# A change to a kernel

A Trainium2 kernel in raw Bass. Each change is traced through the code before it is run; then its result is given, and at the end why.

## The inputs

From the reference program:

~~~python
D_MODEL = 1024
BATCH = 1
SEQ = 256
DEPTH = 1
CHUNK = 64
SG_BLOCK = 128
A_WIDTH = 1024
A_GROUPS = 8
A_GROUP_DIM = A_WIDTH // A_GROUPS
B_WIDTH = 1024
B_GROUPS = 8
CONV_WIDTH = 3
D_FF = 4 * D_MODEL
N_BRANCHES = 2
EPS = 1e-6
IN_COLS = 2 * A_WIDTH + 3 * B_WIDTH + N_BRANCHES * D_MODEL
DEPTH_2 = 2
Q_BLOCK = 128
ROPE_THETA = 500000.0
NORM_EPS = 1e-6
N_MIXERS = 2
DA_HEADS = 8
DA_HEAD_DIM = D_MODEL // (2 * DA_HEADS)
DA_ROT = DA_HEAD_DIM // 4
MLA_HEADS = 16
MLA_Q_RANK = 384
MLA_KV_RANK = 256
MLA_NOPE = 64
MLA_ROPE = 32
MLA_V = 64
FFN_HIDDEN = 2816
N_DA_LAYERS = (DEPTH_2 + N_MIXERS - 1) // N_MIXERS
N_MLA_LAYERS = DEPTH_2 // N_MIXERS
_drawn_inputs = setup_inputs
def setup_inputs(seed=0):
    out = dict(first_inputs(seed))
    for name, value in second_inputs(seed + 1).items():
        if name != "x":
            out[name + "_2"] = value
    return out
def setup_inputs(seed=0):
    import zlib
    import numpy as np
    out = dict(_drawn_inputs(seed))
    spreads = {}
    factors = {'b_gate': 8.0,
     'attn_norm_g_2': 5.714,
     'ffn_norm_g_2': 7.228,
     'da_lam_q1_2': 8.0,
     'da_lam_k1_2': 3.233,
     'da_lam_q2_2': 2.768,
     'da_subln_g_2': 7.923,
     'mla_q_norm_g_2': 25.026,
     'mla_kv_norm_g_2': 30.852,
     'ffn_conv_b_2': 6.789,
     'final_norm_g_2': 32.211}
    for name, (base, spread) in spreads.items():
        noise = np.random.default_rng([zlib.crc32(name.encode()), seed]).standard_normal(out[name].shape)
        drawn = base * np.exp(spread * noise) if base else spread * noise
        out[name] = __import__('jax').numpy.asarray(drawn.astype(out[name].dtype))
    for name, factor in factors.items():
        out[name] = (out[name] * factor).astype(out[name].dtype)
    return out
~~~

## The kernel

This version passes the check below. Parts that the changes do not touch are left out, as marked.

~~~python
from contextlib import ExitStack
import concourse.bass as bass
from concourse import mybir
import numpy as np
ALU = mybir.AluOpType
ACT = mybir.ActivationFunctionType
AX = mybir.AxisListType
F32 = mybir.dt.float32
F32R = mybir.dt.float32r
P = 128
SEQ = 256
TT = SEQ // P
# ... lines 13 to 19 left out
FFN = 2816
FB = FFN // P
# ... lines 22 to 28 left out
RING = 4
# ... lines 30 to 42 left out
CONV_ROWS = 2 * FB
# ... lines 44 to 51 left out
N_WO = N_DA + 12
N_FFN0 = N_WO + 4
N_MLA = N_FFN0 + 2 * FB
N_UKV = N_MLA + 3
N_UQ = N_UKV + 2
N_WO2 = N_UQ + 8
N_FFN1 = N_WO2 + 4
N_END = N_FFN1 + 2 * FB
PLAIN = [n for n in range(N_END) if n < N_FF or N_MLA <= n < N_UKV or N_UQ <= n < N_FFN1]
def bank_of(n):
    if n in (N_WO2 + 1, N_WO2 + 3):
        return (n + 2) % RING
    return n % 2 if N_UQ <= n < N_WO2 else n % RING
# ... lines 65 to 67 left out
def is_down(m):
    return m in (2 * FB - 4, 2 * FB - 2) or (m >= 3 and m % 2 == 1 and m != 2 * FB - 5)
def up_chunk(j):
    return j if j < 3 else 2 * j - 2
def down_chunk(j, units):
    return 2 * j + 3 if j < units - 2 else units + j
def chunk_words(n):
    n0 = gated_stage(n)
    if n0 is not None:
        return D if is_down(n - n0) else KT * PAIR
    if n == N_MLA:
# ... lines 79 to 82 left out
def gated_stage(n):
    return next((n0 for n0 in (N_FFN0, N_FFN1) if n0 <= n < n0 + 2 * FB), None)
def raw_slot(n):
    n0 = gated_stage(n)
    return n % RAW if n0 is None else n % RAW + RAW * ((n - n0) % 4 // 2)
def loads(n):
    n0 = gated_stage(n)
    if N_UQ <= n < N_WO2:
        return 4
    return 2 if n0 is not None and not is_down(n - n0) else 1
def landed_count(n):
    return 16 * sum(loads(m) for m in range(N_MIX, n + 1) if raw_slot(m) == raw_slot(n))
def landed_per_pass(n):
    return 16 * (RING // RAW if gated_stage(n) is None else loads(n))
# ... lines 97 to 150 left out
def build(nc, a, out):
    ctx = ExitStack()
    with ctx:
# ... lines 154 to 158 left out
        whl = sb("whl", [P, RING, 2, SLOT], F32R)
# ... lines 160 to 234 left out
        py, px = psum[:, 4], psum[:, 5]
        pxs = psum[:, 5:7].rearrange("p c a b -> p c (a b)")
        landed = [sem(f"landed{s}") for s in range(2 * RAW)]
        hi_ready = sem("hi_ready")
        lo_ready = sem("lo_ready")
        chunk_used = sem("chunk_used")
        bank_free = [sem(f"bank_free{b}") for b in range(RING)]
# ... lines 242 to 308 left out
        def late_z(l, j, units):
            return int(l > 0 and isinstance(j, int) and j >= units - 2)
# ... lines 311 to 316 left out
        def _(sp):
# ... lines 318 to 331 left out
            def slot_free(n, i=0):
                if not isinstance(i, int):
                    sp.wait_ge(lo_ready, i * RING + (n - (RAW if gated_stage(n) is None else 2 * RAW) + 1))
                elif raw_before(n) is not None:
                    sp.wait_ge(lo_ready, raw_before(n) + 1)
                if n == N_FFN0 + RAW:
                    sp.wait_ge(chunk_used, N_WO + 2)
                if n == N_FFN1 + RAW:
# ... lines 340 to 350 left out
            def load_mix(s, i=0):
                first = (IN_CG, IN_XS, IN_BG, IN_U)[s]
                src = w_in[:, :, bass.ds(i * PAIR + first, PAIR)]
                if isinstance(i, int) and s < RAW:
                    sp.wait_ge(lo_ready, s + 1)
# ... lines 356 to 383 left out
            with sp.Fori(1, 4) as i:
# ... lines 385 to 387 left out
            with sp.Fori(0, 4) as i:
# ... lines 389 to 395 left out
            def load_ffn(n0, units, load_up, load_down):
                for j in range(3):
                    load_up(n0 + j, j)
                with sp.Fori(0, units // 2 - 2) as i:
# ... lines 400 to 403 left out
                if gated_stage(n0) is None:
                    load_down(n0 + 2 * units - 5, units - 4)
                    load_up(n0 + 2 * units - 4, units - 1)
                else:
                    load_up(n0 + 2 * units - 5, units - 1)
                    load_down(n0 + 2 * units - 4, units - 4)
                for j in range(units - 3, units):
                    load_down(n0 + down_chunk(j, units), j)
# ... lines 412 to 435 left out
            for l, n0 in ((0, N_FFN0), (1, N_FFN1)):
                if l == 1:
                    load(N_MLA, w_mla[:, :, 2 * PAIR:])
                    load(N_MLA + 1, w_mla[:, :, PAIR:2 * PAIR])
                    load(N_MLA + 2, w_mla[:, :, 0:PAIR])
# ... lines 441 to 447 left out
                load_ffn(n0, FB, lambda n, j, i=0: load_gated_up(w_up, n, j, i),
                         lambda n, j, i=0: load(n, w_down[:, bass.ds(j, 1), :], i))
            sp.wait_ge(chunk_used, N_FFN1)
# ... lines 451 to 458 left out
        def _(pe):
            mm = nc.tensor.matmul
            def weight(n, part, cols, kt, c0, m):
                return whl[:, n % RING, part, kt * cols + c0:kt * cols + c0 + m]
# ... lines 463 to 474 left out
            def take(n, i=0):
                pe.wait_ge(lo_ready, i * RING + (n + 1))
                if not (isinstance(i, int) and uses(n) + i == 0):
# ... lines 478 to 542 left out
            def v_rows(n):
                order = [(t, at) for t in range(TT) for at in range(KT // 2)]
                for t, at in order:
# ... lines 546 to 548 left out
                    if t == 0 and at == KT // 4:
                        pe.wait_ge(lo_ready, n + 1)
# ... lines 551 to 594 left out
            with pe.Fori(1, 4) as i:
                mixer(i)
            with pe.Fori(0, 4) as i:
# ... lines 598 to 609 left out
            def ffn(l, n0, units, kts, k):
                f = ffs[l]
                def up_unit(j, m, q, i=0, first=None):
                    n = n0 + m
                    pe.wait_ge(lo_ready, i * RING + (n + 1))
                    if not (isinstance(j, int) and j < 2):
# ... lines 616 to 638 left out
                def down_tokens(j, m, q, i=0):
                    n = n0 + m
                    pe.wait_ge(lo_ready, i * RING + (n + 1))
                    pe.wait_ge(f["z_ready"], j + 1)
                    end = isinstance(j, int) and j == units - 1
                    z = zT[:, q, late_z(l, j, units), :, :]
# ... lines 645 to 651 left out
                def down_unit(j, m, q, i=0):
# ... lines 653 to 655 left out
                    pe.wait_ge(lo_ready, i * RING + (n + 1))
                    pe.wait_ge(f["z_ready"], j + 1)
                    begin = isinstance(j, int) and j == 0
                    end = isinstance(j, int) and j == units - 1
                    for blk in range(KT):
                        for kt in range(kts):
                            z = zT[:, q, kt + late_z(l, j, units), :, :]
# ... lines 663 to 679 left out
                with pe.Fori(1, units // 2 - 2) as i:
# ... lines 681 to 684 left out
                if l == 0:
                    down_unit(units - 4, 2 * units - 5, 0)
                    up_unit(units - 1, 2 * units - 4, 1)
                else:
                    up_unit(units - 1, 2 * units - 5, 1)
                    down_unit(units - 4, 2 * units - 4, 0)
                for j in range(units - 3, units):
                    down_unit(j, down_chunk(j, units), j % 2)
# ... lines 693 to 702 left out
            def rows(step, h, ts=range(TT), ats=range(KT // 2), by_tile=False):
# ... lines 704 to 707 left out
                for t, at in order:
                    kt = h * (KT // 2) + at
                    if t == 0 and at == 0:
                        pe.wait_ge(lo_ready, n + 1)
# ... lines 712 to 775 left out
            def wo(c, kts):
                n = N_WO + 2 * (kts[0] // 4) + c // 2
                pe.wait_ge(lo_ready, n + 1)
# ... lines 779 to 866 left out
            ffn(1, N_FFN0, FB, 1, FFN0)
            project(N_MLA, hT, cols=160, blocks=((0, P), (64, HEAD)), first=h_tile(MLA))
            mean(MLA)
            project(N_MLA + 1, hT)
            project(N_MLA + 2, hT)
# ... lines 872 to 877 left out
            pe.wait_ge(bank_free[N_MLA % RING], uses(N_MLA) + 1)
# ... lines 879 to 891 left out
            def value_rows(c, t):
                n = N_UKV + c
                if c == 0:
                    pe.wait_ge(ffs[1]["up_read"], FB)
                else:
                    pe.wait_ge(v_read, t + 1)
                for kt in range(2):
                    w_hi, w_lo = [whl[:, n % RING, part, kt * D:(kt + 1) * D].rearrange(
# ... lines 900 to 903 left out
            pe.wait_ge(lo_ready, N_UKV + 1)
            for b in range(RING):
# ... lines 906 to 913 left out
            pe.wait_ge(lo_ready, N_UKV + 2)
# ... lines 915 to 918 left out
            pe.wait_ge(lo_ready, N_UQ + 1)
# ... lines 920 to 993 left out
            ffn(2, N_FFN1, FB, 1, FFN1)
        @block.scalar
        def _(act):
            step = Steps(act, act_step)
            fn = nc.scalar.activation
            def split_hi(n, i=0):
                if isinstance(i, int):
                    n, i = n + i * RING, 0
                if n >= N_END:
                    return
                slot, w = n % RING, chunk_words(n)
                act.wait_ge(landed[raw_slot(n)], i * landed_per_pass(n) + landed_count(n))
                if not (isinstance(i, int) and n + i * RING < RING):
                    act.wait_ge(chunk_used, i * RING + (n - RING + 1))
                fn(whl[:, slot, 0, 0:w], landing(n)[:, 0:w], ACT.Copy).then_inc(hi_ready, 1)
# ... lines 1009 to 1024 left out
            def split_hi_half(n, half):
                act.wait_ge((half_landed if half == 0 else rest_landed)[n], 16)
                cols = slice(half * SLOT // 2, (half + 1) * SLOT // 2)
                fn(whl[:, n, 0, cols], landing(n)[:, cols], ACT.Copy).then_inc(half_hi if half == 0 else hi_ready, 1)
# ... lines 1029 to 1040 left out
            def free_wait(n, i=0):
                act.wait_ge(chunk_used, i * RING + (n + 1))
# ... lines 1043 to 1087 left out
            def mixer(i):
# ... lines 1089 to 1091 left out
                if not (isinstance(i, int) and i == 0):
# ... lines 1093 to 1100 left out
                if not (isinstance(i, int) and i == 0):
# ... lines 1102 to 1129 left out
            def ffn(l, n0, units, k, gain=None):
                f = ffs[l]
                conv = lambda tap, b, j: vcol[:, bass.ds(j + (conv_col(l - 1, tap) + FB * b), 1)]
                def unit(j, m, i=0, ahead=None):
                    q = j % 2 if isinstance(j, int) else (m // 2 + 1) % 2
                    if ahead is None:
                        ahead = (m + 3, m + 4) if l == 0 else (m + 4, m + 5)
                    def split(k):
                        if k < len(ahead):
                            split_hi(n0 + ahead[k], i)
                    if l in WIDE:
                        act.wait_ge(chunk_used, i * RING + (n0 + m + 1))
# ... lines 1142 to 1145 left out
                    else:
                        last = isinstance(j, int) and j == units - 1
# ... lines 1148 to 1156 left out
                    late = late_z(l, j, units)
                    if m > 1 and not late:
                        act.wait_ge(chunk_used, i * RING + (n0 + m + 2))
# ... lines 1160 to 1170 left out
                unit(0, 0, ahead=(3,) if l == 0 else (4,))
                unit(1, 1, ahead=(4,) if l == 0 else (5,))
                unit(2, 2)
                passes = units // 2 - 2
                whole = passes if l == 0 else passes - 2
                with act.Fori(0, whole) as i:
# ... lines 1177 to 1181 left out
                if l == 0:
                    unit(units - 1, 2 * units - 4)
                    split_hi(n0 + 2 * units + 1)
                else:
                    unit(units - 1, 2 * units - 5, ahead=(2 * units, 2 * units + 1))
# ... lines 1187 to 1335 left out
            output_squares(3)
            output_deviation(3, 1)
            round_outputs(3)
            for c in range(4):
                act.wait_ge(wo_read, c + 1)
                round_x(c, column("ffn_norm_g_2", 0))
                square_x(c)
            ffn(1, N_FFN0, FB, FFN0, column("attn_norm_g_2", KT))
            def latent(s):
                act.wait_ge(bank_free[(N_MLA + s) % RING], uses(N_MLA + s) + 1)
                for k in LATENTS[s]:
                    fn(lat[:, k, 0, :], hf[:, k, :], ACT.Identity, scale=latent_gain(k)).then_inc(lat_hi, 1)
                if s == 0:
                    fn(sq[0][:, 0, :], hf[:, 4, :], ACT.Square).then_inc(lat_sq, 1)
                else:
                    at = min(LATENTS[s])
                    fn(sq[s], hf[:, at:at + 2, :], ACT.Square).then_inc(lat_sq, 1)
            def latent_deviation(half, at):
                act.wait_ge(lat_mean, at + 1)
                fn(std[:, half, :], px[:, half, :], ACT.Sqrt, bias=eps[:, 0:1]).then_inc(lat_std, 1)
            split_hi(N_MLA + LEAD)
            deviation(MLA)
            latent(0)
            split_hi(N_MLA + 1 + LEAD)
            latent(1)
            split_hi(N_MLA + 2 + LEAD)
            latent_deviation(1, 0)
            latent(2)
            for c in range(2):
                split_hi(N_UKV + c + LEAD)
                if c == 1:
                    latent_deviation(0, 1)
                if c == 0:
                    take_reciprocal(1)
                for t in range(TT):
                    if c == 0 and t == 1:
                        free_wait(N_UKV)
                    else:
                        act.wait_ge(kv_done, 5 + 2 * c + t)
                    fn(v_sb[:, t, c * 512:(c + 1) * 512].rearrange("p (a b) -> p a b", a=2), up[t][:],
                       ACT.Copy, scale=r_tok[:, TT + t:TT + t + 1]).then_inc(v_read, 1)
            split_hi(N_UQ + LEAD)
            def pair_out(p):
                act.wait_ge(pv_done, DA_HEADS + p + 1)
                fn(mT[:, p, 0, :], out_bank(p), ACT.Copy).then_inc(o_hi, 1)
            split_hi(N_UQ + LEAD + 1)
            for c in range(1, 9):
                if c > 2:
                    pair_out(c - 3)
                exponentials(c - 1, DA_HEADS + c - 1, up)
                if c > 1:
                    take_turned(DA_HEADS + c - 2, 2)
                if c < 8:
                    split_hi(N_UQ + c + LEAD + 1)
            pair_out(6)
            take_turned(DA_HEADS + 7, 2)
            split_hi(N_WO2 + LEAD + 1)
            pair_out(7)
            square_stage(N_WO2, column("ffn_norm_g_2", KT), LEAD + 1)
            ffn(2, N_FFN1, FB, FFN1)
            y_flat = t_act[:].rearrange("p a b c -> p (a b c)")
            act.wait_ge(y_sum, 1)
            fn(y_flat, psum[:, 2:4].rearrange("p c a b -> p (c a b)"), ACT.Square,
               accum_out=ystat[:, 0, 0:1]).then_inc(y_sq, 1)
            act.wait_ge(y_sq, 1)
            fn(ystat[:, 1, 0:1], ystat[:, 0, 0:1], ACT.Sqrt, bias=eps[:, 0:1], scale=1.0 / D).then_inc(y_std, 1)
            for half in range(2):
                if half == 0:
                    act.wait_ge(y_sum, 2)
                else:
                    act.wait_ge(chunk_used, N_END)
                fn(y_flat[:, half * D // 2:(half + 1) * D // 2], bank[2 + half].rearrange("p a b -> p (a b)"), ACT.Square,
                   accum_out=(xstat[:, 0, 0:1], ystat[:, 0, 1:2])[half]).then_inc(y_sq, 1)
            act.wait_ge(y_sq, 3)
            act.wait_ge(y_first, 1)
            fn(ystat[:, 1, 1:2], ystat[:, 0, 1:2], ACT.Sqrt, bias=xstat[:, 1, 0:1], scale=1.0 / D).then_inc(y_std, 1)
            act.wait_ge(y_gained, 2)
            act.wait_ge(y_rec, 1)
            fn(v_sb[:, 1, D // 2:], v_sb[:, 1, D // 2:], ACT.Copy, scale=ystat[:, 2, 1:2]).then_inc(y_last, 1)
            act.wait_ge(y_last, 1)
# ... lines 1416 to 1427 stand in the diff
            for h in range(MLA_HEADS):
                ins = nc.gpsimd.tensor_copy(k_sb[rows, h, :], hf[rows, 6, :])
# ... lines 1430 to 1435 stand in the diff
            tt, ts, stt, copy = (nc.vector.tensor_tensor, nc.vector.tensor_scalar, nc.vector.scalar_tensor_tensor,
                                 nc.vector.tensor_copy)
            def split_lo(n, i=0):
                if isinstance(i, int):
                    n, i = n + i * RING, 0
                if n >= N_END:
                    return
                slot, w = n % RING, chunk_words(n)
                dve.wait_ge(hi_ready, i * RING + (n + 1))
                tt(whl[:, slot, 1, 0:w], landing(n)[:, 0:w], whl[:, slot, 0, 0:w].bitcast(F32),
                   ALU.subtract).then_inc(lo_ready, 1)
            def chunk_wait(n, i=0):
                dve.wait_ge(chunk_used, i * RING + (n + 1))
            def add_squares(k, c):
                dve.wait_ge(sq_ready, sum(SQUARES[:k]) + c + 1)
                ins = tt(ss[:], ss[:], sq[c - 1], ALU.add)
                if c == 1:
                    step.wait(step.mark(ins))
                else:
                    ins.then_inc(ss_ready, 1)
            def sum_squares(k):
                for c in (1, 2):
                    add_squares(k, c)
            def sum_tree(tiles, dst):
                step.wait(step.mark(tt(tiles[:, 0:4, :], tiles[:, 0:4, :], tiles[:, 4:8, :], ALU.add)))
                step.wait(step.mark(tt(tiles[:, 0:2, :], tiles[:, 0:2, :], tiles[:, 2:4, :], ALU.add)))
                return tt(dst, tiles[:, 0, :], tiles[:, 1, :], ALU.add)
            def sum_x(k, half=0):
                dve.wait_ge(sq_ready, sum(SQUARES[:k + 1]))
                sum_tree(hf[:], ss[:, half, :]).then_inc(ss_ready, 1)
            def sum_x_gain():
                for kt in range(KT // 2):
                    last = step.mark(stt(sq_gain[:, kt, :], xT[:, kt, :], final_g[:, kt:kt + 1], xT[:, kt, :],
                                         ALU.mult, ALU.mult))
                step.wait(last)
                dve.wait_ge(sq_ready, sum(SQUARES[:QKV]) + 1)
                sum_tree(sq_gain, ss[:, 0, :]).then_inc(ss_ready, 1)
            def add_pair(k, c):
                dve.wait_ge(sq_ready, sum(SQUARES[:k]) + c + 1)
                a = hf[:, 0:2, :] if c == 1 else ss[:]
                step.wait(step.mark(tt(ss[:], a, hf[:, 2 * c:2 * c + 2, :], ALU.add)))
            def reciprocal_deviation(k, half=0):
                dve.wait_ge(std_ready, sum(SUMS[:k]) + half + 1)
                return nc.vector.reciprocal(rstd[:, half, :], std[:, half, :])
            def over_blocks(row):
                return row.unsqueeze(1).broadcast_to([row.shape[0], 2, SEQ])
            def gain(name, kt):
                c = COL[name] + kt
                return vcol[:, c:c + 1]
            def split_lo_half(n, half):
                dve.wait_ge(half_hi if half == 0 else hi_ready, n + 1)
                cols = slice(half * SLOT // 2, (half + 1) * SLOT // 2)
                tt(whl[:, n, 1, cols], landing(n)[:, cols], whl[:, n, 0, cols].bitcast(F32),
                   ALU.subtract).then_inc(half_lo if half == 0 else lo_ready, 1)
            def rest_h(kt):
                dve.wait_ge(h_hi, kt // 2 * 2 + 2)
                stt(hT[:, kt, 1, :], bank[kt // 2][:, kt % 2, :], mix_g[:, kt:kt + 1], hT[:, kt, 0, :].bitcast(F32),
                    ALU.mult, ALU.subtract).then_inc(h_ready, 1)
            def rest_x(k, c, gain):
                for kt in (2 * c, 2 * c + 1):
                    dve.wait_ge(h_hi, KT * k + kt + 1)
                    stt(hT[:, kt, 1, :], xT[:, kt, :], gain(kt), hT[:, kt, 0, :].bitcast(F32), ALU.mult,
                        ALU.subtract).then_inc(h_ready, 1)
            nc.vector.memset(eps[:, 2:3], EPS * EPS)
            nc.vector.memset(eps[:, 0:2], EPS).then_inc(const_set, 1)
            for w in (D, Q_RANK, KV_RANK):
                nc.vector.memset(ones[w][:], 1.0 / w)
            nc.vector.memset(wsT[CHUNK:P, :, 0:CHUNK], 0.0)
            nc.vector.memset(conv_in[:, :, :, 0:2], 0.0).then_inc(const_set, 1)
            dve.wait_ge(mix_turned, 1)
            copy(mix_g[:], bank[3][:, 0, 0:KT]).then_inc(mix_g_read, 1)
            for t in range(TT):
                dve.wait_ge(x_std, t + 1)
                step.wait(step.mark(nc.vector.reciprocal(xstat[:, 2, t:t + 1], xstat[:, 1, t:t + 1])))
                ts(vtok[:, t, :], x_rows[:, t, :], xstat[:, 2, t:t + 1], None, ALU.mult).then_inc(xn_ready, 1)
            split_lo_half(0, 0)
            dve.wait_ge(mix_g_read, 1)
            for kt in range(KT):
                if kt == KT // 2:
                    split_lo_half(0, 1)
# ... lines 1516 to 1570 left out
                    first = ts(dst, src[:, 2:], col(2), None, ALU.mult)
                else:
                    first = ts(dst, src[:, 2:], col(2), bias, ALU.mult, ALU.add)
                step.wait(step.mark(first))
                step.wait(step.mark(stt(dst, src[:, 1:SEQ + 1], col(1), dst, ALU.mult, ALU.add)))
                return stt(dst, src[:, 0:SEQ], col(0), dst, ALU.mult, ALU.add)
            def mixer(i, spatial=False):
                n = N_MIX
                split_lo(n + LEAD, i)
                split_lo(n + 1 + LEAD, i)
                if spatial:
                    take_vectors()
                chunk_wait(n + 1, i)
                dve.wait_ge(bank_free[0], i + (uses(n) + 1))
                own = i + (uses(n + 1) + 1)
                tt(conv_in[:, 0, :, 2:], bank[1][:], t_act[:, 1, :, :], ALU.mult).then_inc(bank_free[1], 1)
                dve.wait_ge(bank_free[1], own)
                for b in range(2):
                    col = lambda tap: vcol[:, bass.ds(i * 2 + (COL["conv_w"] + KT * tap + b), 1)]
                    step.wait(step.mark(convolve(0, b, col)))
                if spatial:
                    take_ws()
                split_lo(n + 2 + LEAD, i)
                chunk_wait(n + 2, i)
                tt(t_dve[:, 1, :, :], conv_out[:, 0, :, :], bank[2][:], ALU.mult).then_inc(bank_free[2], 1)
                if spatial:
                    mix_scale()
                    take_lambda()
                split_lo(n + 3 + LEAD, i)
                dve.wait_ge(c_hi, i + 1)
                dve.wait_ge(bank_free[2], i + (uses(n + 2) + 1))
                tt(cT[:, bass.ds(i * 2, 2), 1, :], t_dve[:, 1, :, :], cT[:, bass.ds(i * 2, 2), 0, :].bitcast(F32),
                   ALU.subtract).then_inc(c_ready, 1)
                dve.wait_ge(bank_free[3], i + (uses(n + 3) + 1))
                if spatial:
                    dve.wait_ge(mix_read, A_GROUPS)
                tt(t_dve[:, 0, :, :], t_act[:, 0, :, :], mixed[:, bass.ds(i * 2, 2), :], ALU.mult).then_inc(a_f, 1)
                dve.wait_ge(a_hi, i + 1)
                tt(aT[:, bass.ds(i * 2, 2), 1, :], t_dve[:, 0, :, :], aT[:, bass.ds(i * 2, 2), 0, :].bitcast(F32),
                   ALU.subtract).then_inc(a_ready, 1)
            mixer(0, spatial=True)
            with dve.Fori(1, 4) as i:
                step.enter(i - 1, 6)
                mixer(i)
            step.leave(3)
            with dve.Fori(0, 4) as i:
                n = N_GATE
                for s in range(4):
                    split_lo(n + s + LEAD, i)
                    if s % 2 == 1:
                        chunk_wait(n + s, i)
                        dve.wait_ge(bank_free[s - 1], i + (uses(n + s - 1) + 1))
                        tt(conv_out[:, s // 2, :, :], bank[s][:], t_act[:, s // 2, :, :],
                           ALU.mult).then_inc(bank_free[s], 1)
                        dve.wait_ge(bank_free[s], i + (uses(n + s) + 1))
                tt(t_dve[:, 0, :, :], conv_out[:, 0, :, :], conv_out[:, 1, :, :], ALU.add).then_inc(m_f, 1)
                dve.wait_ge(m_hi, i + 1)
                tt(mT[:, bass.ds(i * 2, 2), 1, :], t_dve[:, 0, :, :], mT[:, bass.ds(i * 2, 2), 0, :].bitcast(F32),
                   ALU.subtract).then_inc(m_ready, 1)
            def square_stage(n0, k, gain, lead=LEAD):
                if lead > LEAD:
                    split_lo(n0 + lead)
                for c in range(4):
                    n = n0 + c
                    chunk_wait(n)
                    tt(xT[:, 2 * c:2 * c + 2, :], xT[:, 2 * c:2 * c + 2, :], bank[bank_of(n)][:],
                       ALU.add).then_inc(bank_free[bank_of(n)], 1)
                    if c < 3 and lead == LEAD:
                        split_lo(n + lead)
                    rest_x(k, c, gain)
                    if c > 0:
                        add_pair(k, c)
                    if 0 < c < 3 and lead > LEAD:
                        split_lo(n + lead)
                tt(ss[:, 0, :], ss[:, 0, :], ss[:, 1, :], ALU.add).then_inc(ss_ready, 1)
                split_lo(n0 + 3 + lead)
            def ffn(l, n0, units, k, gain=None):
                f = ffs[l]
                def unit(j, m, i=0, ahead=None):
                    q = j % 2 if isinstance(j, int) else (m // 2 + 1) % 2
# ... lines 1651 to 1657 stand in the diff
                    row = t_act[:, q, :, :] if l == 0 else conv_in[:, q, :, 2:]
                    if l in WIDE:
                        dve.wait_ge(f["low"], j + 1)
                        tt(row, up_sums[q][:, :, 0, :], t_act[:, q, :, :], ALU.add).then_inc(f["up_read"], 1)
                        dve.wait_ge(f["up_read"], j + 1)
                        tt(row, row, scale, ALU.mult).then_inc(f["scaled"], 1)
                    else:
                        tt(row, up[q][:], scale, ALU.mult).then_inc(f["up_read"], 1)
                    if l == 0:
                        dve.wait_ge(f["scaled" if l in WIDE else "up_read"], j + 1)
                        stt(t_dve[:, q, :, :], t_act[:, q, :, :], 0.0, t_act[:, q, :, :], ALU.max,
                            ALU.mult).then_inc(f["z_f"], 1)
                        split(0)
                        split(1)
                        z_lo, z_f, z_hi = zT[:, q, :, 1, :], t_dve[:, q, :, :], zT[:, q, :, 0, :]
                    else:
                        def tap(t, b):
                            dst = conv_out[:, q, b, :]
                            return stt(dst, conv_in[:, q, b, t:SEQ + t],
                                       vcol[:, bass.ds(j + (conv_col(l - 1, t) + FB * b), 1)], dst, ALU.mult, ALU.add)
                        split(0)
                        dve.wait_ge(f["conv_b"], j + 1)
                        near = [step.mark(tap(1, b)) for b in range(2)]
                        step.wait(near[0])
                        tap(0, 0).then_inc(f["conv_g"], 1)
                        step.wait(near[1])
                        value = step.mark(tap(0, 1))
                        step.wait(value)
                        dve.wait_ge(f["silu"], j + 1)
                        tt(t_dve[:, q, 0, :], t_act[:, q, 0, :], conv_out[:, q, 1, :], ALU.mult).then_inc(f["z_f"], 1)
                        split(1)
                        z_lo, z_f, z_hi = zT[:, q, late, 1, :], t_dve[:, q, 0, :], zT[:, q, late, 0, :]
                    dve.wait_ge(f["z_hi"], j + 1)
                    tt(z_lo, z_f, z_hi.bitcast(F32), ALU.subtract).then_inc(f["z_ready"], 1)
                if k != FFN1:
                    split_lo(n0 + 2)
                step.wait(step.mark(reciprocal_deviation(k)))
                unit(0, 0, ahead=(3,))
                unit(1, 1, ahead=(4,))
                unit(2, 2)
                passes = units // 2 - 2
                whole = passes if l == 0 else passes - 1
                with dve.Fori(0, whole) as i:
                    step.enter(i, 0 if l == 0 else 6)
                    unit(i * 2 + 3, 4, i)
                    unit(i * 2 + 4, 6, i)
                step.leave(whole)
                if whole < passes:
                    unit(whole * 2 + 3, 4, whole)
                    unit(whole * 2 + 4, 6, whole)
                if l == 0:
                    unit(units - 1, 2 * units - 4)
# ... lines 1710 to 1716 stand in the diff
                    if c < 3:
                        dve.wait_ge(f["sum_done"], c + 1)
                    else:
                        chunk_wait(n0 + 2 * units - 1)
                    tt(xT[:, 2 * c:2 * c + 2, :], xT[:, 2 * c:2 * c + 2, :], bank[c][:], ALU.add).then_inc(f["x_done"], 1)
                    if c > 0:
                        rest_x(k + 1, c - 1, gain)
                    if k + 1 != QKV and c > 1:
                        add_pair(k + 1, c - 1)
                rest_x(k + 1, 3, gain)
                if k + 1 == QKV:
                    sum_x_gain()
                else:
                    add_pair(k + 1, 3)
                    tt(ss[:, 0, :], ss[:, 0, :], ss[:, 1, :], ALU.add).then_inc(ss_ready, 1)
            square_stage(N_OUT, FF, column("norm_ff_g", 0))
            ffn(0, N_FF, FF_UNITS, FF, lambda kt: both_g[:, kt:kt + 1])
            def take_deviation():
                dve.wait_ge(std_ready, sum(SUMS[:QKV]) + 1)
                step.wait(step.mark(nc.vector.reciprocal(r_da[:, 1, :], r_da[:, 0, :])))
                ts(r_da[:, 2, :], r_da[:, 1, :], DA_SCALE, None, ALU.mult).then_inc(r_ready, 1)
            def normalise_x():
                for kt in range(KT):
                    stt(xT[:, kt, :], xT[:, kt, :], gain("norm_final_g", kt), rstd[:, 1, :], ALU.mult, ALU.mult)
            def rope(x, t):
                dve.wait_ge(rows_read, 2 * QK_STEPS[x] + t + 1)
                if 2 * x + t > 0:
                    dve.wait_ge(rope_done, 2 * x + t)
                half = DA_ROT // 2
                src = qk_rows[x % 2][:, t, :].rearrange("p (g e) -> p g e", e=DA_DIM)
                cos, sin = [rope_da[:, k, t:t + 1, :] for k in range(2)]
                groups = 2 * PAIR // DA_DIM
                over = lambda table: table.broadcast_to([P, groups, table.shape[2]])
                one, two = [conv_out[:, k, 0, 0:groups * DA_ROT].rearrange("p (g e) -> p g e", e=DA_ROT) for k in range(2)]
                tt(one, src[:, :, 0:DA_ROT], over(cos), ALU.mult)
                tt(two[:, :, 0:half], src[:, :, half:DA_ROT], over(sin[:, :, 0:half]), ALU.mult)
                last = step.mark(tt(two[:, :, half:], src[:, :, 0:half], over(sin[:, :, half:]), ALU.mult))
                step.wait(last)
                tt(src[:, :, 0:DA_ROT], one, two, ALU.add).then_inc(rope_done, 1)
            def pair_max(p):
                q = p % 4
                dve.wait_ge(score_done, p + 1)
                step.wait(step.mark(nc.vector.memset(ups[0:CHUNK, :, :, CHUNK:P], MASKED)))
                flat = ups.rearrange("p c a b -> p c (a b)")
                largest = stat[:, q, 0:4].rearrange("p (c t) -> p t c", t=TT)
                for t, cols in enumerate((slice(0, P), slice(P, 3 * P))):
                    ins = nc.vector.tensor_reduce(largest[:, t, :], flat[:, :, cols], AX.X, ALU.max, negate=True)
                ins.then_inc(neg_max, 1)
            def weights(h):
                q = h % 4
                dve.wait_ge(prob_ready, h + 1)
                step.wait(step.mark(nc.vector.reciprocal(stat[:, q, 8:12], stat[:, q, 4:8])))
                scaled = step.mark(ts(stat[:, q, 12:14], stat[:, q, 10:12], lam[:, 5:6], None, ALU.mult))
                if h >= 2:
                    dve.wait_ge(turn_done, h - 1)
                tiles = (slice(0, P), slice(P, 3 * P))
                for t, cols in enumerate(tiles):
                    first = step.mark(ts(attn[:, h % 2, cols], prob[:, h % 2, 0, cols], stat[:, q, 8 + t:9 + t], None,
                                         ALU.mult))
                step.wait(first)
                for t, cols in enumerate(tiles):
                    ins = stt(attn[:, h % 2, cols], prob[:, h % 2, 1, cols], stat[:, q, 12 + t:13 + t],
                              attn[:, h % 2, cols], ALU.mult, ALU.add)
                ins.then_inc(attn_ready, 1)
            def take_outputs(c):
                dve.wait_ge(pv_done, 2 * c + 2)
                copy(opair[:, :, c], py[:].rearrange("p b (t e) -> p t b e", t=TT)).then_inc(o_ready, 1)
            def norm_outputs(c):
                dve.wait_ge(ostd_ready, max(1, c))
                dve.wait_ge(o_ready, c + 1)
                k = slice(4 * c, 4 * c + 4)
                step.wait(step.mark(nc.vector.reciprocal(ostat[:, 2, k], ostat[:, 1, k])))
                factor = ostat[:, 2, k].rearrange("p (t b) -> p t b", t=TT).unsqueeze(3).broadcast_to([P, TT, 2, P])
                tt(opair[:, :, c], opair[:, :, c], factor, ALU.mult).then_inc(of_ready, 1)
            def split_outputs(c):
                dve.wait_ge(o_hi, c + 1)
                stt(mT[:, 2 * c:2 * c + 2, 1, :], da_out_bank(c)[:], subln[:, 0:1],
                    mT[:, 2 * c:2 * c + 2, 0, :].bitcast(F32), ALU.mult, ALU.subtract).then_inc(om_ready, 1)
            n = N_DA + LEAD
            split_lo(n)
# ... lines 1797 to 1866 left out
            ffn(1, N_FFN0, FB, FFN0, column("attn_norm_g_2", KT))
            def latent_out(s):
                n = N_MLA + s
                chunk_wait(n)
                b = bank[n % RING]
# ... lines 1872 to 1877 left out
                ins.then_inc(bank_free[n % RING], 1)
# ... lines 1879 to 1884 left out
            dve.wait_ge(lo_ready, N_MLA + 2)
            split_lo(N_MLA + LEAD)
# ... lines 1887 to 1889 left out
            split_lo(N_MLA + 1 + LEAD)
            latent_out(1)
            latent_rest(1)
            split_lo(N_MLA + 2 + LEAD)
            dve.wait_ge(bank_free[N_MLA % RING], uses(N_MLA) + 1)
# ... lines 1895 to 1908 left out
            for c in range(2):
                split_lo(N_UKV + c + LEAD)
                for b in (range(RING) if c == 0 else (1, 0, 2, 3)):
# ... lines 1912 to 1954 left out
            dve.wait_ge(lo_ready, N_WO2 + 2)
# ... lines 1956 to 1959 left out
            ffn(2, N_FFN1, FB, FFN1)
# ... lines 1961 to 1990 left out
~~~

## The check

Each version is built for the chip and then run in the instruction-level simulator with its race detector on. The run must end, and the outputs must be finite and agree with the reference within bounds. A version can fail by a data race, a semaphore race, a deadlock, NaN or inf, wrong values, a read of memory that it has not written, or a refusal by the build. The simulator fills memory that was never written with NaN and refuses most reads of bytes that still belong to an earlier tile. The race detector takes semaphore waits and drains, with what follows from them, as order. Queue order serves between TensorE's matmuls and transposes, except in the row-tile case below; on another engine it does not order a compute instruction's write after an earlier compute instruction's read, whatever the distance. It also counts as data races, when nothing orders them, two engines on one PSUM bank and 32-partition quadrant, reads included; two matmuls from different row tiles of one tiling mode into one bank and quadrant; and two Pool instructions in which different Q7 cores both read or both write the same 16 partitions, the cores being counted from each operand's start partition. A wait on an engine's compute instruction covers its earlier compute instructions. Most reads of SBUF or PSUM bytes last written under another tensor's name are refused, padding included.

## Change 1, to the kernel above

~~~diff
--- before.py
+++ after.py
@@ -1416,12 +1416,21 @@
             act.dma_start(out[0, P:2 * P, D // 2:], v_sb[:, 1, D // 2:]).then_inc(y_stored, 16)
         @block.gpsimd
         def _(pool):
-            def split_lo(n):
-                pool.wait_ge(hi_ready, n + 1)
-                pool.wait_ge(lo_ready, n)
+            def split_lo(n, i=0):
+                pool.wait_ge(hi_ready, i * RING + (n + 1))
+                pool.wait_ge(lo_ready, i * RING + n)
                 w = chunk_words(n)
                 nc.gpsimd.tensor_tensor(whl[:, n % RING, 1, 0:w], landing(n)[:, 0:w], whl[:, n % RING, 0, 0:w].bitcast(F32),
                                         ALU.subtract).then_inc(lo_ready, 1)
+            def down_splits(n0):
+                split_lo(n0 + 3)
+                split_lo(n0 + 5)
+                with pool.Fori(0, FB // 2 - 3) as i:
+                    split_lo(n0 + 7, i)
+                    split_lo(n0 + 9, i)
+                for m in range(2 * FB - 4, 2 * FB):
+                    split_lo(n0 + m)
+            down_splits(N_FFN0)
             split_lo(N_MLA + 1)
             pool.wait_ge(kpe_ready, 1)
             rows = slice(NOPE, P)
@@ -1430,6 +1439,7 @@
             ins.then_inc(kpe_spread, 1)
             split_lo(N_WO2)
             split_lo(N_WO2 + 1)
+            down_splits(N_FFN1)
         @block.vector
         def _(dve):
             step = Steps(dve, dve_step)
@@ -1651,7 +1661,9 @@
                     ahead = (m + 3, m + 4) if ahead is None else ahead
                     late = late_z(l, j, units)
                     def split(k):
-                        if k < len(ahead):
+                        if k < len(ahead) and not (l > 0 and is_down(ahead[k])):
+                            if l > 0:
+                                dve.wait_ge(lo_ready, i * RING + (n0 + ahead[k]))
                             split_lo(n0 + ahead[k], i)
                     chunk_wait(n0 + m, i)
                     scale = over_blocks(rstd[:, 0, :])
@@ -1710,7 +1722,9 @@
                     split_lo(n0 + 2 * units + 1)
                 else:
                     unit(units - 1, 2 * units - 5, ahead=(2 * units - 1,))
-                    split_lo(n0 + 2 * units)
+                    if l == 1:
+                        dve.wait_ge(lo_ready, N_MLA)
+                        split_lo(N_MLA)
                 if gain is None:
                     return
                 for c in range(4):
~~~

### Trace

1. Inventory of the diff.
 - Pool `split_lo(n, i=0)`: both waits gain `i * RING` (`hi_ready`, `lo_ready`). It still writes `whl` slot `n % RING`, part 1.
 - New Pool `down_splits(n0)`: chunks n0+3, n0+5, an 8-trip loop over 7 and 9, then 40 to 43. It is called for N_FFN0 before `split_lo(N_MLA + 1)`.
 - A second call follows `split_lo(N_WO2 + 1)`, for N_FFN1.
 - DVE `split(k)`: skipped when `l > 0 and is_down(ahead[k])`; otherwise, for l > 0, a new `lo_ready` wait comes first.
 - DVE tail: `split_lo(n0 + 2 * units)` becomes a wait on `lo_ready` N_MLA plus `split_lo(N_MLA)`, for l == 1 only.

2. Which chunks are down chunks? FB = 22, so m runs 0..43. `is_down(m)` is true for m in (40, 42) and for odd m >= 3 except 39. That gives 3, 5, ..., 37 (18 chunks) and 40, 41, 42, 43, so 22 in all. The up chunks are 0, 1, 2, 4, 6, ..., 38 and 39, also 22. The exception of 39 agrees with `up_unit(units - 1, 2 * units - 5, 1)` on PE.

3. Pool's list: 3, 5; `Fori(0, FB // 2 - 3)` is 8 trips. Trip 0 gives 7 and 9, trip 4 gives 23 and 25, trip 7 gives 35 and 37. Then 40, 41, 42, 43. These are exactly the 22 down chunks. Chunk 39 is not among them, so DVE must take it.

4. Pool addressing inside the loop: `n % RING` is computed from n0+7 or n0+9, and each trip advances 4 = RING, so the slot stays. `raw_slot` contains `(n - n0) % 4 // 2`, also periodic in 4 given RAW dividing 4. `landing` itself is left out. `chunk_words(n0 + 7)` gives D on every trip, right for all down chunks there. The operands are in SBUF (`whl` by `sb(...)`), which GpSimd can access.

5. Start of FFN0 (l = 1). The earlier splits and `if k != FFN1: split_lo(n0 + 2)` bring `lo_ready` up to n0+3, if LEAD is 2. LEAD is unprinted, but the FFN1 case, which omits n0+2 after a stage with LEAD + 1, agrees with 2. Pool's `split_lo(n0 + 3)` waits for `hi_ready` n0+4 and `lo_ready` n0+3. DVE `unit(0, 0, ahead=(3,))` skips 3. `unit(1, 1, ahead=(4,))` waits `lo_ready >= n0 + 4`, which Pool's increment supplies. `unit(2, 2)` has ahead (5, 6): 5 is skipped, and 6 waits n0+6. Pool's 5 waits n0+5, supplied by DVE's 4. The handoff alternates properly.

6. Could the two incrementers of `lo_ready` race? Every Pool split waits for `lo_ready` equal to its own index, and every DVE split for l > 0 waits likewise. Increment n+1 is thus issued only after increment n has been seen. With that chain, a count of n+1 can be met by just one set of increments. No semaphore race through this stretch.

7. Could Pool write part 1 of a slot that PE still reads? Pool waits `hi_ready >= n + 1`. ScalarE's `split_hi` raises that after `act.wait_ge(chunk_used, ... n - RING + 1)`. The release by PE carries through to Pool. Closed by that ScalarE line.

8. DVE loop for l > 0: `passes = 22 // 2 - 2 = 9`, `whole = passes - 1 = 8`. `unit(i * 2 + 3, 4, i)` leaves `ahead` at its default, (7, 8). The test is on `ahead[k]` without i.
 - Trip 0: 7 skipped (Pool), 8 waits n0+8 and is split. The second unit has ahead (9, 10): 9 skipped, 10 split.
 - Trip 4: Pool 23, DVE 24, Pool 25, DVE 26.
 - Trip 7: Pool 35, DVE 36, Pool 37, DVE 38. After it `lo_ready` is n0+39.

9. Peeled pass: `if whole < passes: unit(whole * 2 + 3, 4, whole)` is `unit(19, 4, 8)`. Is chunk 39 still split there? m = 4 gives ahead (7, 8), with i = 8 meaning chunks 7+32 = 39 and 8+32 = 40. Before the change, `split_lo(n0 + 7, 8)` normalised by `n, i = n + i * RING, 0` to n0+39, and the words and landing followed from the true chunk. The new test calls `is_down(7)`, which is true, so the branch is not taken. Chunk 39 is an up chunk, yet DVE skips it.

10. The second split in that unit: `is_down(8)` is false, so DVE executes `dve.wait_ge(lo_ready, 8 * 4 + n0 + 8)`, that is `lo_ready >= n0 + 40`. The last value is n0+39, and the missing increment is chunk 39's own lo split. Does anything between `ahead` and `split` rewrite the indices? The diff context prints the lines of `unit` there: only `ahead`, `late` and `def split`. Nothing adjusts them.

11. Can Pool supply it? After 37, Pool's next call is `split_lo(n0 + 40)`, which waits `lo_ready >= n0 + 40`, the same unreachable value. ScalarE increments `hi_ready` only, and PE only waits on `lo_ready`. DVE's later code cannot run since its queue is stopped at the wait. Its later `unit(21, 39, ahead=(43,))` names 43 only, so 39 would not be split there either.

12. The others then stop. PE's last up unit, `up_unit(units - 1, 2 * units - 5, 1)`, waits `lo_ready >= n0 + 40`. SP's loads wait on `lo_ready` for raw slots. There is no path out. No earlier wait in FFN0 fails by the counts in steps 5 to 8.

13. Remaining places. The tail's `wait_ge(lo_ready, N_MLA)` and `split_lo(N_MLA)` would be in order after Pool's chunk 43, and for l = 2 the old call returned at N_END anyway. Pool's `split_lo(N_MLA + 1)` then follows DVE's N_MLA. The second `down_splits` would meet the same peeled pass at N_FFN1, but FFN0 comes first.

14. Weighing: the handoff, slots and Pool coverage close, but the peeled pass tests the unshifted index, so chunk 39 of the first gated FFN has no lo split. It depends on no timing. DVE and Pool both wait for `lo_ready` N_FFN0+40 while it stays at N_FFN0+39. The forecast is a deadlock.

Verdict before the run: it deadlocks (chance of passing: 3 in 100).

### Result

The version deadlocked.

~~~text
DeadlockException: Deadlock detected!
simulate(): machine quiescent with 8 timeline(s) still parked — deadlock:
  Core 0: DVE waits for PL, PL waits for DVE.
  The program has branches, so an instruction said to be still to come may never run.
  Core 0: DVE is stuck at I-7343 (EventSemaphore, just before kernel.py:1455): lo_ready (Sem105) is 127 and must be >= 128. PL I-6265 (TensorTensor, kernel.py:1423) would add 1, but PL is stuck at it; 39 more instructions would add to it.
  Core 0: PL is stuck at I-6265 (TensorTensor, kernel.py:1423): lo_ready (Sem105) is 127 and must be >= 128. DVE I-7344 (TensorTensor, kernel.py:1455) would add 1, but comes 1 instruction after I-7343, where DVE is stuck; 39 more instructions would add to it.
  Core 0: PE is stuck at I-3510 (EventSemaphore, just before kernel.py:467): lo_ready (Sem105) is 127 and must be >= 128. PL I-6265 (TensorTensor, kernel.py:1423) would add 1, but PL is stuck at it; 39 more instructions would add to it.
  Core 0: SP is stuck at I-360 (DMACopy, kernel.py:331): lo_ready (Sem105) is 127 and must be >= 128. PL I-6265 (TensorTensor, kernel.py:1423) would add 1, but PL is stuck at it; 39 more instructions would add to it.
  Core 0: ACT is stuck at I-5755 (Activation, kernel.py:1150): up_read1 (Sem184) is 20 and must be >= 21. DVE I-7348 (TensorTensor, kernel.py:1677) would add 1, but comes 3 instructions after I-7343, where DVE is stuck; 1 more instruction would add to it.
~~~

## Trying a fix

Step 9 found it: `is_down(ahead[k])` ignores the peeled pass's `i`, so chunk 39 gets no lo split. N_FFN0 is 88, so DVE and Pool both need `lo_ready` 128 and it holds 127. The test has to see the chunk that `split_lo` will take.

~~~diff
--- before.py
+++ after.py
@@ -1662,5 +1662,5 @@
                     late = late_z(l, j, units)
                     def split(k):
-                        if k < len(ahead) and not (l > 0 and is_down(ahead[k])):
+                        if k < len(ahead) and not (l > 0 and is_down(ahead[k] + (i * RING if isinstance(i, int) else 0))):
                             if l > 0:
                                 dve.wait_ge(lo_ready, i * RING + (n0 + ahead[k]))
~~~

The peeled pass now takes 39 on DVE after `lo_ready` N_FFN0+39 and leaves 40 to 43 to Pool. Loop trips keep their split, and FFN1 gets the same cure. Each split still follows its predecessor, so the counts close through `N_MLA`. The remaining risk is order that DVE formerly got from `hi_ready` in the last two units; `conv_b`, `silu` and `z_hi` probably supply it, though some lines are left out. A pass is likely. Chance of passing: 88 in 100.

The patched version passed the check.

The pass confirms that the split of chunks between DVE and Pool closes in both gated FFNs, the peeled passes included; the patched version was not run on a chip. The patch cures the fault, gives up no part of the change and writes no new wait; in the peeled pass it lets DVE reach the wait and split of chunk 39 and drops those of 40 and 42. The forecast's "probably supply it", on the order that `hi_ready` used to give, leaned on left-out lines; the check reported no race there.

## Why change 1 failed

The rule comes from the code: a wait passes only when its count is reached, so each chunk's lo split needs exactly one owner. Before the change, DVE's `split(k)` took every chunk it was given, and `n, i = n + i * RING, 0` inside `split_lo` shifted the index. A rolled `i` needs no shift in the guard, since down chunks repeat by 4 over the eight trips. The missing increment depends on no timing, so a chip would hang too (not run).

The trace in hindsight. Steps 9 and 10 decided it. Step 6 is false in "every DVE split for l > 0 waits likewise": `split_lo(n0 + 2)` for FFN0 has no such `lo_ready` wait; only the splits through `split(k)` and the new `split_lo(N_MLA)` gained one. Step 5 inferred LEAD as 2 from printed calls, its own line being left out, and step 4 took `landing` unseen; neither carries the verdict. Step 10 found DVE going on to chunk 40 but did not say that Pool also owns it. The second occurrence, which step 13 places in FFN1, is removed in the patched version by the same edited guard. The first result settles that nothing earlier stopped the run.

To carry over. When a loop's splits are shared out between engines by a predicate on a base index, evaluate it for every iteration, peeled ones included, with the full shifted index, and check that each chunk has exactly one owner.
